# A change to a kernel

A Trainium2 kernel in raw Bass. Each change is traced through the code before it is run; then its result is given, and at the end why.

## The inputs

From the reference program:

~~~python
D_MODEL = 1024
BATCH = 1
SEQ = 512
DEPTH = 1
MEM_LEN = 256
MEM_HEADS = 4
MEM_HEAD_DIM = D_MODEL // 8
RET_HEADS = 4
RET_QK_DIM = D_MODEL // 8
RET_V_DIM = D_MODEL // 4
RET_CHUNK = 128
ROPE_BASE = 10000.0
POOL_WINDOWS = (2, 4, 8, 16)
POOL_GROUP = D_MODEL // 8
POOL_WIDTH = POOL_GROUP * len(POOL_WINDOWS)
FFN_HIDDEN = 4 * D_MODEL
N_BRANCHES = 3
EPS = 1e-6
RET_QK_W = RET_HEADS * RET_QK_DIM
RET_V_W = RET_HEADS * RET_V_DIM
MEM_Q_W = MEM_HEADS * MEM_HEAD_DIM
COL_SIZES = (RET_QK_W, RET_QK_W, RET_V_W, RET_V_W, POOL_WIDTH, MEM_Q_W, N_BRANCHES * D_MODEL)
COL_SPLITS = tuple(int(s) for s in np.cumsum(COL_SIZES)[:-1])
IN_PROJ_W = int(sum(COL_SIZES))
kernel_name = "hybrid_retention_pool_memory_encoder"
_drawn_inputs = setup_inputs
def setup_inputs(seed: int = 0) -> dict:
    key = jax.random.key(seed)
    ks = jax.random.split(key, 20)
    f32 = jnp.float32
    def dense(k, shape, fan_in):
        return jax.random.normal(k, shape, f32) * (fan_in ** -0.5)
    base = 1.0 - 2.0 ** (-5.0 - jnp.arange(RET_HEADS, dtype=f32))
    base_logit = jnp.log(base) - jnp.log1p(-base)
    decay_logit = base_logit[None, None, :] + 0.05 * jax.random.normal(ks[3], (DEPTH, 2, RET_HEADS), f32)
    return {
        "x": jax.random.normal(ks[0], (BATCH, SEQ, D_MODEL), f32),
        "mem": jax.random.normal(ks[1], (BATCH, MEM_LEN, D_MODEL), f32),
        "w_in": dense(ks[2], (DEPTH, D_MODEL, IN_PROJ_W), D_MODEL),
        "ret_decay_logit": decay_logit,
        "w_ret_o": dense(ks[4], (DEPTH, RET_V_W, D_MODEL), RET_V_W),
        "w_pool_grp": dense(ks[5], (DEPTH, len(POOL_WINDOWS), POOL_GROUP, POOL_GROUP), POOL_GROUP),
        "pool_scale": 1.0 + 0.1 * jax.random.normal(ks[6], (DEPTH, POOL_WIDTH), f32),
        "w_pool_o": dense(ks[7], (DEPTH, POOL_WIDTH, D_MODEL), POOL_WIDTH),
        "w_mem_kv": dense(ks[8], (DEPTH, D_MODEL, 2 * MEM_Q_W), D_MODEL),
        "w_mem_o": dense(ks[9], (DEPTH, MEM_Q_W, D_MODEL), MEM_Q_W),
        "w_out": dense(ks[10], (DEPTH, D_MODEL, D_MODEL), D_MODEL),
        "w_ff1": dense(ks[11], (DEPTH, D_MODEL, FFN_HIDDEN), D_MODEL),
        "w_ff2": dense(ks[12], (DEPTH, FFN_HIDDEN, D_MODEL), FFN_HIDDEN),
        "norm1_g": 1.0 + 0.05 * jax.random.normal(ks[13], (DEPTH, D_MODEL), f32),
        "norm2_g": 1.0 + 0.05 * jax.random.normal(ks[14], (DEPTH, D_MODEL), f32),
        "mem_norm_g": 1.0 + 0.05 * jax.random.normal(ks[15], (D_MODEL,), f32),
        "final_norm_g": 1.0 + 0.05 * jax.random.normal(ks[16], (D_MODEL,), f32),
    }
def setup_inputs(seed=0):
    import zlib
    import numpy as np
    out = dict(_drawn_inputs(seed))
    spreads = {}
    factors = {'mem_norm_g': 8.0, 'pool_scale': 4.135, 'norm2_g': 3.112}
    for name, (base, spread) in spreads.items():
        noise = np.random.default_rng([zlib.crc32(name.encode()), seed]).standard_normal(out[name].shape)
        drawn = base * np.exp(spread * noise) if base else spread * noise
        out[name] = __import__('jax').numpy.asarray(drawn.astype(out[name].dtype))
    for name, factor in factors.items():
        out[name] = (out[name] * factor).astype(out[name].dtype)
    return out
~~~

## The kernel

This version passes the check below. Parts that the changes do not touch are left out, as marked.

~~~python
from contextlib import ExitStack
import numpy as np
import concourse.bass as bass
from concourse import mybir
FP32 = mybir.dt.float32
FP32R = mybir.dt.float32r
ALU = mybir.AluOpType
ACT = mybir.ActivationFunctionType
AX = mybir.AxisListType
P = 128
D = 1024
S = 512
KD = D // P
TT = S // P
M = 256
MT = M // P
HEADS = 4
VD = 256
POOL_WINDOWS = (2, 4, 8, 16)
PAD = max(POOL_WINDOWS) // 2
HIDDEN = 4 * D
N_BRANCHES = 3
EPS = 1e-6
QK_SCALE = float(P) ** -0.5
BLOCK = 1024
RING = 5
DEPTH = 4
AHEAD = 3
KB = 1024
COL_Q, COL_K, COL_V, COL_G = 0, 512, 1024, 2048
COL_POOL, COL_MQ, COL_GATES = 3072, 3584, 4096
REACH = S - P
SPAN = REACH + S
# ... lines 34 to 75 left out
        elif kind in fixed:
# ... lines 77 to 87 left out
LAST_TURN = ("ret_t", HEADS - 1)
BLOCK_STEPS = ("mem_k", "mem_v", "mem_q", "pool", "q", "k", "v", "g")
LATE = 16 * 8
class Tally:
    def __init__(self):
        self.n = 0
    def next(self):
        self.n += 1
        return self.n
def slot_of(n, merge_first, merge_blocks):
    if merge_first <= n < merge_first + merge_blocks:
        return (n - merge_first) % 5
    return n % 4
def encoder_kernel(nc, x, mem, w_in, ret_decay_logit, w_ret_o, w_pool_grp, pool_scale, w_pool_o,
# ... lines 102 to 104 left out
    MERGE_BLOCKS = 5 * KD
    OUT0 = MERGE0 + MERGE_BLOCKS
    FFN0 = OUT0 + KD
    HALF = HIDDEN // P // 2
    GROUP = HALF // 2
    FFN_HALF_BLOCKS = HALF + 2 * GROUP
    BLOCKS = FFN0 + 2 * FFN_HALF_BLOCKS
    slots = [slot_of(n, MERGE0, MERGE_BLOCKS) for n in range(BLOCKS)]
    loads = [slots[:n + 1].count(slots[n]) for n in range(BLOCKS)]
    FF1_BANKS = ((0, 1), (2, 3))
    FF2_BANKS = (((2, 3, 4, 5), (6, 7, 0, 1)), ((4, 5, 6, 7), (0, 1, 2, 3)))
    used_merge = list(USED_A)
    used_out = [u + (KD if b < 6 else 0) for b, u in enumerate(used_merge)]
    used_ffn = list(used_out)
    for b, n in ((0, KD // 2), (1, KD // 2), (6, KD + 1), (7, KD)):
        used_ffn[b] += n
    ff1_uses, ffn_uses, at_now = [], [], list(used_ffn)
    for half in range(2):
        ff1_uses.append([at_now[b] for b in FF1_BANKS[half]])
# ... lines 124 to 131 left out
    with ctx:
        BASE = 16512
        def at(name, kb, shape, dtype=FP32):
            size = int(np.prod(shape[1:])) * 4
            assert BASE + kb * KB + size <= 229344, name
            return nc.alloc_sbuf_tensor_at(name, shape, dtype, offset=int(BASE + kb * KB))
        def sem(name):
            return ctx.enter_context(nc.semaphore(name))
        h_hi, h_lo = at("h_hi", 0, [P, KD, S], FP32R), at("h_lo", 16, [P, KD, S], FP32R)
        w_hi = [at(f"w_hi{s}", 32 + 4 * s, [P, BLOCK], FP32R) for s in range(RING)]
        w_lo = [at(f"w_lo{s}", 52 + 4 * s, [P, BLOCK], FP32R) for s in range(RING)]
# ... lines 143 to 167 left out
        mrg_hi, mrg_lo = at("mrg_hi", 156, [P, KD, S], FP32R), at("mrg_lo", 172, [P, KD, S], FP32R)
        ident = at("ident", 188, [P, P])
# ... lines 170 to 172 left out
        gain_x, gain_mem = at("gain_x", 197, [P, D]), at("gain_mem", 201, [P, D])
        gain_rows, ones_row = at("gain_rows", 16, [1, 2, D]), at("ones_row", 24, [1, P])
        sig = [at("sig_ret", 189, [P, S]), at("sig_pool", 191, [P, S]), at("sig_mem", 193, [P, S])]
        x_cols = [at(f"x_cols{s}", 197 + 2 * s, [P, TT, P]) for s in range(4)]
        sumsq, square = at("sumsq", 205, [P, S]), [at("square0", 2, [P, S]), at("square1", 4, [P, S])]
        h2_hi, h2_lo = at("h2_hi", 92, [P, KD, S], FP32R), at("h2_lo", 108, [P, KD, S], FP32R)
        x1T, x1 = at("x1T", 124, [P, KD, S]), at("x1", 140, [P, TT, D])
        hid_hi, hid_lo = at("hid_hi", 0, [P, HALF, S], FP32R), at("hid_lo", 156, [P, HALF, S], FP32R)
        relu = [at("relu0", 189, [P, S]), at("relu1", 191, [P, S])]
        relu2 = [at("relu2_0", 193, [P, S]), at("relu2_1", 195, [P, S])]
        gain_f = at("gain_f", 197, [P, D])
        y = [at(f"y{t}", 92 + 4 * t, [P, D]) for t in range(TT)]
        x2g = at("x2g", 108, [P, TT, S])
        taken = [0]
        def tiny(name, n):
            taken[0] += n
            assert taken[0] <= 192
            return at(name, 207 + (taken[0] - n) * 4 / KB, [P, n])
        ssq, msq, rms = tiny("ssq", 8), tiny("msq", 8), tiny("rms", 8)
        minus_half, mean_col = tiny("minus_half", 8), tiny("mean_col", 8)
        logit, lg_work, exp_abs = tiny("logit", 8), tiny("lg_work", 8), tiny("exp_abs", 8)
        lg_z, lg_z2, log_g = tiny("lg_z", 8), tiny("lg_z2", 8), tiny("log_g", 8)
        pscale, gain2 = tiny("pscale", 8), tiny("gain2", 8)
# ... lines 196 to 198 left out
        inv_ms, half_mean = tiny("inv_ms", 8), tiny("half_mean", 8)
        bank = [ctx.enter_context(nc.psum_tensor(f"bank{b}", [P, S], FP32)) for b in range(8)]
# ... lines 201 to 203 left out
        gains_spread, gains_copied = sem("gains_spread"), sem("gains_copied")
        grp_rounded, grp_split, mix_done = sem("grp_rounded"), sem("grp_split"), sem("mix_done")
        raw_in = [sem(f"raw_in{s}") for s in range(RING)]
        x_cols_in = [sem(f"x_cols_in{s}") for s in range(4)]
        stored, slots_cleared = sem("stored"), sem("slots_cleared")
        hi_split, lo_split = sem("hi_split"), sem("lo_split")
        blocks_done = sem("blocks_done")
        bank_free = [sem(f"bank_free{b}") for b in range(8)]
        hi_written = sem("hi_written")
        to_round = sem("to_round")
        consts_set = sem("consts_set")
        squares_summed, msq_set, rms_set = sem("squares_summed"), sem("msq_set"), sem("rms_set")
# ... lines 216 to 227 left out
        ret_turned, ret_ready = sem("ret_turned"), sem("ret_ready")
        sigmoid_g = sem("sigmoid_g")
        merged_ready = sem("merged_ready")
        x_turned, x1_turned, square_set, sumsq_set = sem("x_turned"), sem("x1_turned"), sem("square_set"), sem("sumsq_set")
        h2_ready, hid_ready = sem("h2_ready"), sem("hid_ready")
        ms_done = sem("ms_done")
        half_sums, tokens_done = sem("half_sums"), sem("tokens_done")
        y_ready = [sem("y_ready0"), sem("y_ready1")]
        vec_step, pool_step = sem("vec_step"), sem("pool_step")
# ... lines 237 to 242 left out
        out_v = w_out.rearrange("l (k p) n -> (l p) k n", p=P)
        ff1_v = w_ff1.rearrange("l (k p) n -> (l p) k n", p=P)
        ff2_v = w_ff2.rearrange("l (k p) n -> (l p) k n", p=P)
        x_v = x.rearrange("b (t p) d -> (b p) t d", p=P)
        mem_v = mem.rearrange("b (t p) d -> (b p) t d", p=P)
        y_v = out.rearrange("b (t p) d -> (b p) t d", p=P)
        def r32(ap):
            return ap.bitcast(FP32)
        block = ctx.enter_context(nc.Block())
        @block.sync
        def _(sp):
            def load(n, view, k0, k1, col, width, turn=0):
                if n >= DEPTH:
                    sp.wait_ge(lo_split, turn + n - DEPTH + 1)
                    if not isinstance(turn, int):
                        sp.sem_inc(slots_cleared, 1)
                sp.dma_start(w_raw[slots[n]][:, :].rearrange("p (k n) -> p k n", n=width),
                             view[:, k0:k1, bass.ds(col, width)]).then_inc(raw_in[slots[n]], 16)
# ... lines 261 to 291 left out
            def load_gates(m, shift, turn):
                for b in range(N_BRANCHES):
                    load(MERGE0 + 5 * shift + b, w_in_v, 0, KD, COL_GATES + b * D + m * P, P, turn)
                load(MERGE0 + 5 * shift + 3, ret_o_v, 0, KD, m * P, P, turn)
            def load_pool_mem(m, turn):
                n = MERGE0 + 4
                sp.wait_ge(lo_split, turn + n - DEPTH + 1)
                if not isinstance(turn, int):
                    sp.sem_inc(slots_cleared, 1)
                raw = w_raw[slots[n]]
                sp.dma_start(raw[:, 0:S].rearrange("p (k n) -> p k n", n=P),
                             pool_o_v[:, :, bass.ds(m * P, P)]).then_inc(raw_in[slots[n]], 16)
                sp.dma_start(raw[:, S:BLOCK].rearrange("p (k n) -> p k n", n=P),
                             mem_o_v[:, :, bass.ds(m * P, P)]).then_inc(raw_in[slots[n]], 16)
            load_gates(0, 0, 0)
            sp.wait_ge(ret_ready, KD)
            with sp.Fori(0, KD - 1) as m:
                load_pool_mem(m, 5 * m)
                load_gates(m + 1, 1, 5 * m)
            load_pool_mem(KD - 1, 5 * (KD - 1))
            for s in range(4):
                sp.dma_start(x_cols[s][:, :, :], x_v[:, :, s * P:(s + 1) * P]).then_inc(x_cols_in[s], 16)
            for m in range(KD):
                load(OUT0 + m, out_v, 0, KD, m * P, P)
                if m >= 4:
                    sp.wait_ge(x_turned, m - 3)
                    sp.dma_start(x_cols[m - 4][:, :, :], x_v[:, :, m * P:(m + 1) * P]).then_inc(x_cols_in[m - 4], 16)
            for half in range(2):
                n0 = FFN0 + half * FFN_HALF_BLOCKS
                with sp.Fori(0, HALF // 4) as q:
                    for jj in range(4):
                        load(n0 + jj, ff1_v, 0, KD, q * (4 * P) + (half * HALF + jj) * P, P, 4 * q)
                if half == 0:
                    sp.wait_ge(x_turned, KD)
                    sp.dma_start(gain_f[:, :], final_norm_g.rearrange("(a n) -> a n", a=1).broadcast_to([P, D]))\
                        .then_inc(gain_in, 16)
                for f in range(2):
# ... lines 329 to 331 left out
            for t in range(TT):
                sp.wait_ge(y_ready[0], t + 1)
                sp.wait_ge(y_ready[1], t + 1)
                sp.dma_start(y_v[:, t, :], y[t][:, :]).then_inc(stored, 16)
            sp.wait_ge(stored, 16 * TT)
        @block.tensor
        def _(pe):
            def three(out_ap, wh, wl, xh, xl, first, last):
                pe.matmul(out_ap, wh, xh, start=first, stop=False)
                pe.matmul(out_ap, wh, xl, start=False, stop=False)
                return pe.matmul(out_ap, wl, xh, start=False, stop=last)
            def project(s, out_ap, x_hi, x_lo, tiles, w0=0, tiles_ready=None, before=0):
                for k in range(tiles):
                    if tiles_ready is not None:
                        pe.wait_ge(tiles_ready, before + k + 1)
                    c = slice((w0 + k) * P, (w0 + k + 1) * P)
                    last = three(out_ap, w_hi[s][:, c], w_lo[s][:, c], x_hi[:, k, :], x_lo[:, k, :],
                                 k == 0, k == tiles - 1)
                return last
            def free(b, uses):
                if uses:
                    pe.wait_ge(bank_free[b], uses)
            def read_out(kind, i):
                for b, uses in banks_of[kind, i]:
                    pe.wait_ge(bank_free[b], uses + 1)
            def turn_back_head(i, banks):
                read_out("ret_v", i)
                for c in range(2):
                    for t in range(TT):
                        last = pe.transpose(bank[banks[c][0]][:, t * P:(t + 1) * P],
                                            o_nat[:, t, c * P:(c + 1) * P], ident[:, :])
                    last.then_inc(ret_turned, 1)
            def spread_gain(g, c):
                pe.wait_ge(gain_row_in[g], 16)
                if g:
                    pe.wait_ge(gains_copied, c + 1)
                pe.matmul(bank[c][:, :], ones_row[:, :], gain_rows[:, g, c * S:(c + 1) * S],
                          start=True, stop=True).then_inc(gains_spread, 1)
            pe.wait_ge(consts_set, 3)
            spread_gain(0, 0)
            spread_gain(0, 1)
            spread_gain(1, 0)
# ... lines 374 to 479 left out
            def merge_tile(m, first=False):
                for g in range(N_BRANCHES):
                    pe.wait_ge(lo_split, 5 * m + MERGE0 + g + 1)
                    pe.wait_ge(bank_free[g], m + used_merge[g])
                    project(g, bank[g][:, :], h_hi, h_lo, KD).then_inc(blocks_done, 1)
                    if first and g == 0:
                        for b, uses in banks_of[LAST_TURN]:
                            free(b, uses)
                        turn_back_head(HEADS - 1, banks_of[LAST_TURN])
                pe.wait_ge(lo_split, 5 * m + MERGE0 + 4)
                pe.wait_ge(bank_free[3], m + used_merge[3])
                pe.wait_ge(ret_ready, KD)
                project(3, bank[3][:, :], ret_hi, ret_lo, KD).then_inc(blocks_done, 1)
                pe.wait_ge(lo_split, 5 * m + MERGE0 + 5)
                pe.wait_ge(bank_free[4], m + used_merge[4])
                project(4, bank[4][:, :], pool_hi, pool_lo, 4)
                pe.wait_ge(bank_free[5], m + used_merge[5])
                project(4, bank[5][:, :], att_hi, att_lo, 4, 4).then_inc(blocks_done, 1)
            merge_tile(0, first=True)
            with pe.Fori(1, KD) as m:
                merge_tile(m)
            def turn_back(m):
                pe.wait_ge(bank_free[m % 2], used_out[m % 2] + m // 2 + 1)
                free(7, used_out[7] + m)
                for t in range(TT):
                    last = pe.transpose(bank[7][:, t * P:(t + 1) * P], x1T[:, m, t * P:(t + 1) * P], ident[:, :])
                last.then_inc(x1_turned, 1)
            for m in range(KD):
                pe.wait_ge(x_cols_in[m % 4], 16 * (m // 4 + 1))
                free(6, used_out[6] + m)
                for t in range(TT):
                    last = pe.transpose(bank[6][:, t * P:(t + 1) * P], x_cols[m % 4][:, t, :], ident[:, :])
                last.then_inc(x_turned, 1)
                pe.wait_ge(lo_split, OUT0 + m + 1)
                free(m % 2, used_out[m % 2] + m // 2)
                project(slots[OUT0 + m], bank[m % 2][:, :], mrg_hi, mrg_lo, KD,
                        tiles_ready=merged_ready if m == 0 else None, before=1).then_inc(blocks_done, 1)
                if m:
                    turn_back(m - 1)
            turn_back(KD - 1)
            uses = list(used_ffn)
            for half in range(2):
                n0 = FFN0 + half * FFN_HALF_BLOCKS
                pair = FF1_BANKS[half]
                with pe.Fori(0, HALF // 4) as q:
                    for jj in range(4):
                        b = pair[jj % 2]
                        pe.wait_ge(lo_split, 4 * q + n0 + jj + 1)
                        pe.wait_ge(bank_free[b], 2 * q + uses[b] + jj // 2)
                        project(slots[n0 + jj], bank[b][:, :], h2_hi, h2_lo, KD,
                                tiles_ready=h2_ready if half == jj == 0 else None).then_inc(blocks_done, 1)
                for b in pair:
                    uses[b] += HALF // 2
                if half == 0:
                    pe.wait_ge(sumsq_set, KD - 1)
                    free(6, used_out[6] + KD)
                    for t in range(TT):
                        last = pe.matmul(bank[6][:, t:t + 1], sumsq[:, t * P:(t + 1) * P], mean_col[:, 0:1],
                                         start=True, stop=True)
                    last.then_inc(ms_done, 1)
                for f in range(2):
                    four = FF2_BANKS[half][f]
                    for b in four:
                        free(b, uses[b])
                        uses[b] += 1
                    def add_block(g, t):
                        s, tok = slots[n0 + HALF + f * GROUP + g], slice(t * P, (t + 1) * P)
                        for kk in range(2):
                            k, c = 2 * g + kk, slice(kk * S, (kk + 1) * S)
                            last = three(bank[four[t]][:, :], hid_hi[:, k, tok], hid_lo[:, k, tok],
                                         w_hi[s][:, c], w_lo[s][:, c], k == 0, k == HALF - 1)
                        return last
# ... lines 552 to 565 left out
        def _(act):
            act.preload_act_table(ACT.Exp)
            rounds = Tally()
            def split(n, per=0, i=0):
                s = slots[n]
                act.wait_ge(raw_in[s], 32 * i + 32 if s == RING - 1 else 16 * i + 16 * loads[n])
                if n >= DEPTH:
                    act.wait_ge(blocks_done, per * i + n - DEPTH + 1)
                act.activation(w_hi[s][:, :], w_raw[s][:, :], ACT.Copy).then_inc(hi_split, 1)
            def round_to(dst, src, scale=1.0):
                act.activation(dst, src, ACT.Copy, scale=scale).then_inc(hi_written, 1)
            def square_rows(s):
                act.wait_ge(stage_in[s], 16)
                if s:
                    act.wait_ge(squares_summed, s)
                act.activation(square_junk[:, :], stage[s][:, :], ACT.Square,
                               accum_out=ssq[:, s:s + 1]).then_inc(squares_summed, 1)
            def turn_back_head(i, banks):
                for c, (b, uses) in enumerate(banks):
                    act.wait_ge(bank_free[b], uses + 1)
                    round_to(ret_hi[:, 2 * i + c, :], (work_a, work_c)[c][:, :])
            def copy_gain(g, c):
                act.wait_ge(gains_spread, 2 * g + c + 1)
                act.activation((gain_mem, gain_x)[g][:, c * S:(c + 1) * S], bank[c][:, :], ACT.Copy)\
                    .then_inc(gains_copied, 1)
# ... lines 591 to 688 left out
            def merge_tile(m, first=False):
                for g in range(N_BRANCHES):
                    split(MERGE0 + AHEAD + g, 5, m)
                    act.wait_ge(blocks_done, 5 * m + MERGE0 + g + 1)
                    if g == 0:
                        act.wait_ge(merged_ready, m + 1)
                    act.activation(sig[g][:, :], bank[g][:, :], ACT.Sigmoid).then_inc(bank_free[g], 1)
                    if first and g == 0:
                        turn_back_head(HEADS - 1, banks_of[LAST_TURN])
                split(MERGE0 + AHEAD + 3, 5, m)
                split(MERGE0 + AHEAD + 4, 5, m)
                act.wait_ge(to_round, m + rounds.n + 1)
                round_to(mrg_hi[:, bass.ds(m, 1), :], sig[0][:, :].rearrange("p (a s) -> p a s", a=1))
            merge_tile(0, first=True)
            with act.Fori(1, KD) as m:
                merge_tile(m)
            rounds.n += KD
            act.wait_ge(blocks_done, OUT0)
            def back(m):
                act.wait_ge(x1_turned, m + 1)
                act.activation(x1[:, :, m * P:(m + 1) * P], bank[7][:, :].rearrange("p (t n) -> p t n", n=P),
                               ACT.Copy).then_inc(bank_free[7], 1)
            for m in range(KD):
                split(OUT0 + m + AHEAD)
                act.wait_ge(x_turned, m + 1)
                act.activation(x1T[:, m, :], bank[6][:, :], ACT.Copy).then_inc(bank_free[6], 1)
                if m:
                    back(m - 1)
                act.wait_ge(bank_free[m % 2], used_out[m % 2] + m // 2 + 1)
                if m >= 3:
                    act.wait_ge(sumsq_set, m - 2)
                act.activation((square[m % 2] if m else sumsq)[:, :], x1T[:, m, :], ACT.Square).then_inc(square_set, 1)
                round_to(h2_hi[:, m, :], x1T[:, m, :], gain2[:, m:m + 1])
            back(KD - 1)
            act.wait_ge(sumsq_set, KD - 1)
            for half in range(2):
                n0 = FFN0 + half * FFN_HALF_BLOCKS
                pair = FF1_BANKS[half]
                with act.Fori(0, HALF // 4) as q:
                    for jj in range(4):
                        b = pair[jj % 2]
                        split(n0 + jj + AHEAD, 4, q)
                        act.wait_ge(blocks_done, 4 * q + n0 + jj + 1)
                        act.activation(relu[jj % 2][:, :], bank[b][:, :], ACT.Relu).then_inc(bank_free[b], 1)
                        act.wait_ge(to_round, 4 * q + rounds.n + jj + 1)
# ... lines 734 to 736 left out
                for f in range(2):
                    for g in range(GROUP):
                        n = n0 + HALF + f * GROUP + g
                        if n + AHEAD < BLOCKS:
                            split(n + AHEAD)
                    if half == 1:
                        for t in range(TT):
                            b = FF2_BANKS[half][f][t]
                            act.wait_ge(bank_free[b], ffn_uses[half][f][t] + 1)
                            if 4 * f + t:
                                act.wait_ge(half_sums, 4 * f + t)
                            act.activation(relu[t % 2][:, :], x1[:, t, f * S:(f + 1) * S], ACT.Square,
                                           accum_out=ssq[:, 4 * f + t:4 * f + t + 1]).then_inc(half_sums, 1)
                            if f == 1:
                                act.wait_ge(rms_set, MT + TT + t + 1)
# ... lines 752 to 754 left out
        def _(dve):
            rounded, steps = Tally(), Tally()
            def link(ins):
                ins.then_inc(vec_step, 1)
                dve.wait_ge(vec_step, steps.next())
            def past(counter, value):
                if value > 0:
                    dve.wait_ge(counter, value)
            def split(n, per=0, i=0):
                s = slots[n]
                dve.wait_ge(hi_split, per * i + n + 1)
                dve.tensor_tensor(w_lo[s][:, :], w_raw[s][:, :], r32(w_hi[s][:, :]), ALU.subtract)\
                    .then_inc(lo_split, 1)
            def rest(dst, src, hi, scale=None):
                dve.wait_ge(hi_written, rounded.next())
                if scale is None:
                    return dve.tensor_tensor(dst, src, r32(hi), ALU.subtract)
                return dve.scalar_tensor_tensor(out=dst, in0=src, scalar=scale, in1=r32(hi),
                                                op0=ALU.mult, op1=ALU.subtract)
            def mean_square(s):
                dve.wait_ge(squares_summed, s + 1)
                dve.tensor_scalar(msq[:, s:s + 1], ssq[:, s:s + 1], 1.0 / D, EPS, ALU.mult, ALU.add)\
                    .then_inc(msq_set, 1)
            def norm_rows(s, gain, copied):
                dve.wait_ge(rms_set, s + 1)
                dve.wait_ge(gains_copied, copied)
                dve.scalar_tensor_tensor(out=stage[s][:, :], in0=stage[s][:, :], scalar=rms[:, s:s + 1],
                                         in1=gain[:, :], op0=ALU.mult, op1=ALU.mult).then_inc(normed, 1)
# ... lines 783 to 799 left out
            def window_means(i):
                dve.wait_ge(sums_done, i + 1)
                past(mixed, i)
                link(dve.tensor_tensor(work_a[:, :], sums[i % 2][:, PAD:PAD + S], counts[:, i, :], ALU.mult))
                dve.tensor_tensor(work_a[:, :], work_a[:, :], padded[i % 2][:, PAD:PAD + S], ALU.subtract)\
                    .then_inc(to_round, 1)
                rest(mix_lo[i % 2][:, :], work_a[:, :], mix_hi[i % 2][:, :]).then_inc(mixed, 1)
# ... lines 807 to 940 left out
            def merge_tile(m, hi_before, first=False):
                if first:
                    split(MERGE0 + AHEAD)
                    turn_back_head(HEADS - 1, banks_of[LAST_TURN])
                for g in range(1 if first else 0, 4):
                    split(MERGE0 + AHEAD + g, 5, m)
                for g in range(N_BRANCHES):
                    if g < 2:
                        dve.wait_ge(blocks_done, 5 * m + MERGE0 + 4 + g)
                    dve.wait_ge(bank_free[g], m + used_merge[g] + 1)
                    dve.tensor_tensor(sig[g][:, :], sig[g][:, :], bank[3 + g][:, :], ALU.mult)\
                        .then_inc(bank_free[3 + g], 1)
                    if g == 0:
                        split(MERGE0 + AHEAD + 4, 5, m)
                for g in (0, 1):
                    dve.wait_ge(bank_free[3 + g], m + used_merge[3 + g] + 1)
                dve.tensor_tensor(sig[0][:, :], sig[0][:, :], sig[1][:, :], ALU.add).then_inc(vec_step, 1)
                dve.wait_ge(vec_step, m + chain0 + 1)
                dve.wait_ge(bank_free[5], m + used_merge[5] + 1)
                dve.tensor_tensor(sig[0][:, :], sig[0][:, :], sig[2][:, :], ALU.add).then_inc(to_round, 1)
                dve.wait_ge(hi_written, m + hi_before + 1)
                dve.tensor_tensor(mrg_lo[:, bass.ds(m, 1), :], sig[0][:, :].rearrange("p (a s) -> p a s", a=1),
                                  r32(mrg_hi[:, bass.ds(m, 1), :]), ALU.subtract).then_inc(merged_ready, 1)
            merge_tile(0, rounded.n + 2, first=True)
            with dve.Fori(1, KD) as m:
                merge_tile(m, rounded.n)
            steps.n += KD
            rounded.n += KD
            for m in range(KD):
                split(OUT0 + m + AHEAD)
                dve.wait_ge(bank_free[6], used_out[6] + m + 1)
                dve.wait_ge(blocks_done, OUT0 + m + 1)
                dve.tensor_tensor(x1T[:, m, :], bank[m % 2][:, :], x1T[:, m, :], ALU.add)\
                    .then_inc(bank_free[m % 2], 1)
                rest(h2_lo[:, m, :], x1T[:, m, :], h2_hi[:, m, :], gain2[:, m:m + 1]).then_inc(h2_ready, 1)
            def last_half(t):
                dve.wait_ge(rms_set, MT + TT + t + 1)
                dve.scalar_tensor_tensor(out=y[t][:, S:D], in0=x1[:, t, S:D], scalar=rms[:, t:t + 1],
                                         in1=gain_f[:, S:D], op0=ALU.mult, op1=ALU.mult).then_inc(y_ready[1], 1)
            for half in range(2):
                n0 = FFN0 + half * FFN_HALF_BLOCKS
                pair = FF1_BANKS[half]
                with dve.Fori(0, HALF // 4) as q:
                    for jj in range(4):
# ... lines 985 to 990 left out
                        dve.tensor_tensor(hid_lo[:, bass.ds(4 * q + jj, 1), :],
                                          relu2[jj % 2][:, :].rearrange("p (a s) -> p a s", a=1),
                                          r32(hid_hi[:, bass.ds(4 * q + jj, 1), :]), ALU.subtract)\
                            .then_inc(hid_ready, 1)
                rounded.n += HALF
                if half == 0:
                    dve.wait_ge(ms_done, 1)
                    dve.tensor_scalar(msq[:, 0:4], bank[6][:, 0:4], EPS, None, ALU.add).then_inc(bank_free[6], 1)
                    dve.wait_ge(bank_free[6], used_out[6] + KD + 1)
                    link(dve.reciprocal(inv_ms[:, 0:4], msq[:, 0:4]))
                    dve.wait_ge(bank_free[7], used_out[7] + KD)
                for f in range(2):
                    four, uses = FF2_BANKS[half][f], ffn_uses[half][f]
                    for g in range(GROUP):
# ... lines 1005 to 1011 left out
                            dve.tensor_tensor(x2g[:, g, :], x1[:, g, 0:S], gain_f[:, 0:S], ALU.mult)
                        if half == f == 1 and g == TT:
                            link(dve.tensor_scalar(half_mean[:, 0:4], ssq[:, 0:4], 1.0 / D, EPS, ALU.mult, ALU.add))
                    if half == 0 or f == 0:
                        dve.wait_ge(blocks_done, n0 + HALF + (f + 1) * GROUP)
                    for t in range(TT):
                        if half == f == 1:
# ... lines 1019 to 1032 left out
        @block.gpsimd
        def _(pool):
            pool.memset(minus_half[:, :], -0.5).then_inc(consts_set, 1)
            pool.memset(mean_col[:, :], 1.0 / D).then_inc(consts_set, 1)
            pool.memset(ones_row[:, :], 1.0).then_inc(consts_set, 1)
            pool.wait_ge(consts_set, 3)
            def inv_sqrt(dst, src, width):
                return pool.tensor_tensor(dst, src, minus_half[:, 0:width], ALU.pow)
            for s in range(MT + TT):
                pool.wait_ge(msq_set, s + 1)
                inv_sqrt(rms[:, s:s + 1], msq[:, s:s + 1], 1).then_inc(rms_set, 1)
                if s == 1:
                    pool.wait_ge(hi_split, 1)
                    pool.tensor_tensor(w_lo[slots[0]][:, :], w_raw[slots[0]][:, :], r32(w_hi[slots[0]][:, :]),
                                       ALU.subtract).then_inc(lo_split, 1)
            for b, uses in banks_of["turn", MT + 2] + banks_of["turn", MT + 3]:
                pool.wait_ge(bank_free[b], uses + 1)
            for p in padded:
                pool.memset(p[:, :], 0.0).then_inc(pads_set, 1)
            added = 0
            for kind, i, n, banks in STEPS:
                if kind in ("q", "k"):
                    turn = 2 * i + (kind == "k")
                    pool.wait_ge(halves_swapped, turn + 1)
                    if turn:
                        pool.wait_ge(qk_ready, turn)
                    pool.tensor_tensor(work_b[:, :], swapped[:, :], sin[:, :], ALU.mult).then_inc(sin_done, 1)
                elif kind == "pool":
                    b, uses = banks[0]
                    pool.wait_ge(bank_free[b], uses + 1)
                    if i:
                        pool.wait_ge(mixed, i)
                    width = S + 2 * PAD
                    p, dst, src = padded[i % 2], sums[0], sums[1]
                    ins = pool.tensor_tensor(dst[:, 1:width], p[:, 1:width], p[:, 0:width - 1], ALU.add)
                    lo, hi, reach = 1, width, 1
                    for _ in range(i):
                        ins.then_inc(pool_step, 1)
                        added += 1
                        pool.wait_ge(pool_step, added)
                        src, dst = dst, src
                        lo, hi = lo + reach, hi - reach
                        ins = pool.tensor_tensor(dst[:, lo:hi], src[:, lo + reach:hi + reach],
                                                 src[:, lo - reach:hi - reach], ALU.add)
                        reach *= 2
                    ins.then_inc(sums_done, 1)
                elif kind == "ret_v":
                    pool.wait_ge(var_set, i + 1)
                    inv_sqrt(ret_rstd[:, 0:4], ret_var[:, 0:4], 4).then_inc(rstd_set, 1)
            for m in range(1, KD):
                pool.wait_ge(square_set, m + 1)
                if m > 1:
                    pool.wait_ge(sumsq_set, m - 1)
                pool.tensor_tensor(sumsq[:, :], sumsq[:, :], square[m % 2][:, :], ALU.add).then_inc(sumsq_set, 1)
            for t in range(TT):
                pool.wait_ge(msq_set, MT + TT + t + 1)
                inv_sqrt(rms[:, t:t + 1], msq[:, t:t + 1], 1).then_inc(rms_set, 1)
_INS = ["x", "mem", "w_in", "ret_decay_logit", "w_ret_o", "w_pool_grp", "pool_scale", "w_pool_o",
        "w_mem_kv", "w_mem_o", "w_out", "w_ff1", "w_ff2", "norm1_g", "norm2_g", "mem_norm_g",
# ... lines 1092 to 1107 left out
def kernel(**inputs):
# ... lines 1109 to 1113 left out
    for name, a in {**given, **shape_tables()}.items():
        arrays[f"in_{name}"] = a
        args.append(nc.dram_tensor(f"in_{name}", a.shape, mybir.dt.from_np(a.dtype), kind="ExternalInput").ap())
    out = nc.dram_tensor("out", (1, S, D), FP32, kind="ExternalOutput").ap()
# ... lines 1118 to 1121 left out
~~~

## The check

Each version is built for the chip and then run in the instruction-level simulator with its race detector on. The run must end, and the outputs must be finite and agree with the reference within bounds. A version can fail by a data race, a semaphore race, a deadlock, NaN or inf, wrong values, a read of memory that it has not written, or a refusal by the build. The simulator fills memory that was never written with NaN and refuses most reads of bytes that still belong to an earlier tile.

## Change 1, to the kernel above

~~~diff
--- before.py
+++ after.py
@@ -113,11 +113,17 @@
     loads = [slots[:n + 1].count(slots[n]) for n in range(BLOCKS)]
     FF1_BANKS = ((0, 1), (2, 3))
     FF2_BANKS = (((2, 3, 4, 5), (6, 7, 0, 1)), ((4, 5, 6, 7), (0, 1, 2, 3)))
+    OUT_GROUPS, OUT_COLS = 4, D // 4
+    OUT_BANKS, X1_BANKS = ((6, 7, 0, 1), (4, 5), (0, 1), (6, 7)), (2, 3)
     used_merge = list(USED_A)
     used_out = [u + (KD if b < 6 else 0) for b, u in enumerate(used_merge)]
-    used_ffn = list(used_out)
-    for b, n in ((0, KD // 2), (1, KD // 2), (6, KD + 1), (7, KD)):
-        used_ffn[b] += n
+    out_uses, used_ffn = [], list(used_out)
+    for q in range(OUT_GROUPS):
+        out_uses.append({b: used_ffn[b] for b in OUT_BANKS[q]})
+        for b in OUT_BANKS[q]:
+            used_ffn[b] += TT // len(OUT_BANKS[q])
+    for b in X1_BANKS:
+        used_ffn[b] += OUT_GROUPS
     ff1_uses, ffn_uses, at_now = [], [], list(used_ffn)
     for half in range(2):
         ff1_uses.append([at_now[b] for b in FF1_BANKS[half]])
@@ -173,12 +179,11 @@
         gain_x, gain_mem = at("gain_x", 197, [P, D]), at("gain_mem", 201, [P, D])
         gain_rows, ones_row = at("gain_rows", 16, [1, 2, D]), at("ones_row", 24, [1, P])
         sig = [at("sig_ret", 189, [P, S]), at("sig_pool", 191, [P, S]), at("sig_mem", 193, [P, S])]
-        x_cols = [at(f"x_cols{s}", 197 + 2 * s, [P, TT, P]) for s in range(4)]
-        sumsq, square = at("sumsq", 205, [P, S]), [at("square0", 2, [P, S]), at("square1", 4, [P, S])]
         h2_hi, h2_lo = at("h2_hi", 92, [P, KD, S], FP32R), at("h2_lo", 108, [P, KD, S], FP32R)
-        x1T, x1 = at("x1T", 124, [P, KD, S]), at("x1", 140, [P, TT, D])
+        x1 = at("x1", 140, [P, TT, D])
         hid_hi, hid_lo = at("hid_hi", 0, [P, HALF, S], FP32R), at("hid_lo", 156, [P, HALF, S], FP32R)
         relu = [at("relu0", 189, [P, S]), at("relu1", 191, [P, S])]
+        x1_squares = at("x1_squares", 189, [P, D])
         relu2 = [at("relu2_0", 193, [P, S]), at("relu2_1", 195, [P, S])]
         gain_f = at("gain_f", 197, [P, D])
         y = [at(f"y{t}", 92 + 4 * t, [P, D]) for t in range(TT)]
@@ -189,7 +194,7 @@
             assert taken[0] <= 192
             return at(name, 207 + (taken[0] - n) * 4 / KB, [P, n])
         ssq, msq, rms = tiny("ssq", 8), tiny("msq", 8), tiny("rms", 8)
-        minus_half, mean_col = tiny("minus_half", 8), tiny("mean_col", 8)
+        minus_half = tiny("minus_half", 8)
         logit, lg_work, exp_abs = tiny("logit", 8), tiny("lg_work", 8), tiny("exp_abs", 8)
         lg_z, lg_z2, log_g = tiny("lg_z", 8), tiny("lg_z2", 8), tiny("log_g", 8)
         pscale, gain2 = tiny("pscale", 8), tiny("gain2", 8)
@@ -204,7 +209,7 @@
         gains_spread, gains_copied = sem("gains_spread"), sem("gains_copied")
         grp_rounded, grp_split, mix_done = sem("grp_rounded"), sem("grp_split"), sem("mix_done")
         raw_in = [sem(f"raw_in{s}") for s in range(RING)]
-        x_cols_in = [sem(f"x_cols_in{s}") for s in range(4)]
+        x_in = sem("x_in")
         stored, slots_cleared = sem("stored"), sem("slots_cleared")
         hi_split, lo_split = sem("hi_split"), sem("lo_split")
         blocks_done = sem("blocks_done")
@@ -228,9 +233,7 @@
         ret_turned, ret_ready = sem("ret_turned"), sem("ret_ready")
         sigmoid_g = sem("sigmoid_g")
         merged_ready = sem("merged_ready")
-        x_turned, x1_turned, square_set, sumsq_set = sem("x_turned"), sem("x1_turned"), sem("square_set"), sem("sumsq_set")
-        h2_ready, hid_ready = sem("h2_ready"), sem("hid_ready")
-        ms_done = sem("ms_done")
+        out_done, x1_turned, hid_ready = sem("out_done"), sem("x1_turned"), sem("hid_ready")
         half_sums, tokens_done = sem("half_sums"), sem("tokens_done")
         y_ready = [sem("y_ready0"), sem("y_ready1")]
         vec_step, pool_step = sem("vec_step"), sem("pool_step")
@@ -309,20 +312,19 @@
                 load_pool_mem(m, 5 * m)
                 load_gates(m + 1, 1, 5 * m)
             load_pool_mem(KD - 1, 5 * (KD - 1))
-            for s in range(4):
-                sp.dma_start(x_cols[s][:, :, :], x_v[:, :, s * P:(s + 1) * P]).then_inc(x_cols_in[s], 16)
             for m in range(KD):
-                load(OUT0 + m, out_v, 0, KD, m * P, P)
-                if m >= 4:
-                    sp.wait_ge(x_turned, m - 3)
-                    sp.dma_start(x_cols[m - 4][:, :, :], x_v[:, :, m * P:(m + 1) * P]).then_inc(x_cols_in[m - 4], 16)
+                q, b = m // 2, m % 2
+                load(OUT0 + m, out_v, 4 * b, 4 * b + 4, q * OUT_COLS, OUT_COLS)
+                if m == 4:
+                    sp.wait_ge(blocks_done, OUT0)
+                    for t in range(TT):
+                        sp.dma_start(x1[:, t, :], x_v[:, t, :]).then_inc(x_in, 16)
             for half in range(2):
                 n0 = FFN0 + half * FFN_HALF_BLOCKS
                 with sp.Fori(0, HALF // 4) as q:
                     for jj in range(4):
                         load(n0 + jj, ff1_v, 0, KD, q * (4 * P) + (half * HALF + jj) * P, P, 4 * q)
                 if half == 0:
-                    sp.wait_ge(x_turned, KD)
                     sp.dma_start(gain_f[:, :], final_norm_g.rearrange("(a n) -> a n", a=1).broadcast_to([P, D]))\
                         .then_inc(gain_in, 16)
                 for f in range(2):
@@ -340,10 +342,10 @@
                 pe.matmul(out_ap, wh, xh, start=first, stop=False)
                 pe.matmul(out_ap, wh, xl, start=False, stop=False)
                 return pe.matmul(out_ap, wl, xh, start=False, stop=last)
-            def project(s, out_ap, x_hi, x_lo, tiles, w0=0, tiles_ready=None, before=0):
+            def project(s, out_ap, x_hi, x_lo, tiles, w0=0, tile_ready=None):
                 for k in range(tiles):
-                    if tiles_ready is not None:
-                        pe.wait_ge(tiles_ready, before + k + 1)
+                    if tile_ready is not None:
+                        pe.wait_ge(*tile_ready(k))
                     c = slice((w0 + k) * P, (w0 + k + 1) * P)
                     last = three(out_ap, w_hi[s][:, c], w_lo[s][:, c], x_hi[:, k, :], x_lo[:, k, :],
                                  k == 0, k == tiles - 1)
@@ -367,7 +369,7 @@
                     pe.wait_ge(gains_copied, c + 1)
                 pe.matmul(bank[c][:, :], ones_row[:, :], gain_rows[:, g, c * S:(c + 1) * S],
                           start=True, stop=True).then_inc(gains_spread, 1)
-            pe.wait_ge(consts_set, 3)
+            pe.wait_ge(consts_set, 2)
             spread_gain(0, 0)
             spread_gain(0, 1)
             spread_gain(1, 0)
@@ -498,25 +500,49 @@
             merge_tile(0, first=True)
             with pe.Fori(1, KD) as m:
                 merge_tile(m)
-            def turn_back(m):
-                pe.wait_ge(bank_free[m % 2], used_out[m % 2] + m // 2 + 1)
-                free(7, used_out[7] + m)
+            def out_part(q, t, b):
+                s, tok = slots[OUT0 + 2 * q + b], slice(t * P, (t + 1) * P)
+                four = len(OUT_BANKS[q]) == TT
+                dst, c0 = bank[OUT_BANKS[q][t if four else t // 2]], 0 if four else (t % 2) * OUT_COLS
+                for kk in range(4):
+                    k, c = 4 * b + kk, slice(kk * OUT_COLS, (kk + 1) * OUT_COLS)
+                    if q == t == 0:
+                        pe.wait_ge(merged_ready, k + 2)
+                    last = three(dst[:, c0:c0 + OUT_COLS], mrg_hi[:, k, tok], mrg_lo[:, k, tok],
+                                 w_hi[s][:, c], w_lo[s][:, c], k == 0, k == KD - 1)
+                if t == TT - 1:
+                    last.then_inc(blocks_done, 1)
+                elif b == 1:
+                    last.then_inc(out_done, 1)
+            def turn_x1(q):
+                for b in X1_BANKS:
+                    free(b, used_out[b] + q)
                 for t in range(TT):
-                    last = pe.transpose(bank[7][:, t * P:(t + 1) * P], x1T[:, m, t * P:(t + 1) * P], ident[:, :])
-                last.then_inc(x1_turned, 1)
-            for m in range(KD):
-                pe.wait_ge(x_cols_in[m % 4], 16 * (m // 4 + 1))
-                free(6, used_out[6] + m)
-                for t in range(TT):
-                    last = pe.transpose(bank[6][:, t * P:(t + 1) * P], x_cols[m % 4][:, t, :], ident[:, :])
-                last.then_inc(x_turned, 1)
-                pe.wait_ge(lo_split, OUT0 + m + 1)
-                free(m % 2, used_out[m % 2] + m // 2)
-                project(slots[OUT0 + m], bank[m % 2][:, :], mrg_hi, mrg_lo, KD,
-                        tiles_ready=merged_ready if m == 0 else None, before=1).then_inc(blocks_done, 1)
-                if m:
-                    turn_back(m - 1)
-            turn_back(KD - 1)
+                    four = len(OUT_BANKS[q]) == TT
+                    b = OUT_BANKS[q][t if four else t // 2]
+                    pe.wait_ge(bank_free[b], out_uses[q][b] + (1 if four else t % 2 + 1))
+                    for c in range(2):
+                        f = q * OUT_COLS + c * P
+                        last = pe.transpose(bank[X1_BANKS[c]][:, t * P:(t + 1) * P], x1[:, t, f:f + P], ident[:, :])
+                        if t == TT - 1:
+                            last.then_inc(x1_turned, 1)
+            for q in range(OUT_GROUPS):
+                for b in OUT_BANKS[q]:
+                    free(b, out_uses[q][b])
+                for b in range(2) if q == 0 else ():
+                    pe.wait_ge(lo_split, OUT0 + b + 1)
+                    for t in range(TT):
+                        out_part(q, t, b)
+                for t in range(TT) if q else ():
+                    for b in range(2):
+                        if t == 0:
+                            pe.wait_ge(lo_split, OUT0 + 2 * q + b + 1)
+                        out_part(q, t, b)
+                    if t == 0:
+                        turn_x1(q - 1)
+            turn_x1(OUT_GROUPS - 1)
+            def h2_tile(k):
+                return bank_free[X1_BANKS[k % 2]], used_out[X1_BANKS[k % 2]] + k // 2 + 1
             uses = list(used_ffn)
             for half in range(2):
                 n0 = FFN0 + half * FFN_HALF_BLOCKS
@@ -527,16 +553,9 @@
                         pe.wait_ge(lo_split, 4 * q + n0 + jj + 1)
                         pe.wait_ge(bank_free[b], 2 * q + uses[b] + jj // 2)
                         project(slots[n0 + jj], bank[b][:, :], h2_hi, h2_lo, KD,
-                                tiles_ready=h2_ready if half == jj == 0 else None).then_inc(blocks_done, 1)
+                                tile_ready=h2_tile if half == jj == 0 else None).then_inc(blocks_done, 1)
                 for b in pair:
                     uses[b] += HALF // 2
-                if half == 0:
-                    pe.wait_ge(sumsq_set, KD - 1)
-                    free(6, used_out[6] + KD)
-                    for t in range(TT):
-                        last = pe.matmul(bank[6][:, t:t + 1], sumsq[:, t * P:(t + 1) * P], mean_col[:, 0:1],
-                                         start=True, stop=True)
-                    last.then_inc(ms_done, 1)
                 for f in range(2):
                     four = FF2_BANKS[half][f]
                     for b in four:
@@ -704,23 +723,17 @@
                 merge_tile(m)
             rounds.n += KD
             act.wait_ge(blocks_done, OUT0)
-            def back(m):
-                act.wait_ge(x1_turned, m + 1)
-                act.activation(x1[:, :, m * P:(m + 1) * P], bank[7][:, :].rearrange("p (t n) -> p t n", n=P),
-                               ACT.Copy).then_inc(bank_free[7], 1)
-            for m in range(KD):
-                split(OUT0 + m + AHEAD)
-                act.wait_ge(x_turned, m + 1)
-                act.activation(x1T[:, m, :], bank[6][:, :], ACT.Copy).then_inc(bank_free[6], 1)
-                if m:
-                    back(m - 1)
-                act.wait_ge(bank_free[m % 2], used_out[m % 2] + m // 2 + 1)
-                if m >= 3:
-                    act.wait_ge(sumsq_set, m - 2)
-                act.activation((square[m % 2] if m else sumsq)[:, :], x1T[:, m, :], ACT.Square).then_inc(square_set, 1)
-                round_to(h2_hi[:, m, :], x1T[:, m, :], gain2[:, m:m + 1])
-            back(KD - 1)
-            act.wait_ge(sumsq_set, KD - 1)
+            def round_h2(q):
+                for c in range(2):
+                    k = 2 * q + c
+                    act.wait_ge(x1_turned, k + 1)
+                    round_to(h2_hi[:, k, :], bank[X1_BANKS[c]][:, :], gain2[:, k:k + 1])
+            for q in range(OUT_GROUPS):
+                split(OUT0 + 2 * q + AHEAD)
+                if q:
+                    round_h2(q - 1)
+                split(OUT0 + 2 * q + 1 + AHEAD)
+            round_h2(OUT_GROUPS - 1)
             for half in range(2):
                 n0 = FFN0 + half * FFN_HALF_BLOCKS
                 pair = FF1_BANKS[half]
@@ -739,6 +752,12 @@
                         n = n0 + HALF + f * GROUP + g
                         if n + AHEAD < BLOCKS:
                             split(n + AHEAD)
+                        if half == f == 0 and g < TT:
+                            act.wait_ge(squares_summed, MT + TT + g)
+                            act.activation(x1_squares[:, :], x1[:, g, :], ACT.Square,
+                                           accum_out=ssq[:, g:g + 1]).then_inc(squares_summed, 1)
+                    if half == f == 0:
+                        act.wait_ge(squares_summed, MT + TT + TT)
                     if half == 1:
                         for t in range(TT):
                             b = FF2_BANKS[half][f][t]
@@ -966,13 +985,28 @@
                 merge_tile(m, rounded.n)
             steps.n += KD
             rounded.n += KD
-            for m in range(KD):
-                split(OUT0 + m + AHEAD)
-                dve.wait_ge(bank_free[6], used_out[6] + m + 1)
-                dve.wait_ge(blocks_done, OUT0 + m + 1)
-                dve.tensor_tensor(x1T[:, m, :], bank[m % 2][:, :], x1T[:, m, :], ALU.add)\
-                    .then_inc(bank_free[m % 2], 1)
-                rest(h2_lo[:, m, :], x1T[:, m, :], h2_hi[:, m, :], gain2[:, m:m + 1]).then_inc(h2_ready, 1)
+            def rest_h2(q):
+                for c in range(2):
+                    k = 2 * q + c
+                    rest(h2_lo[:, k, :], bank[X1_BANKS[c]][:, :], h2_hi[:, k, :], gain2[:, k:k + 1])\
+                        .then_inc(bank_free[X1_BANKS[c]], 1)
+            for q in range(OUT_GROUPS):
+                split(OUT0 + 2 * q + AHEAD)
+                if q:
+                    rest_h2(q - 1)
+                split(OUT0 + 2 * q + 1 + AHEAD)
+                four = len(OUT_BANKS[q]) == TT
+                for t in range(TT):
+                    if q == t == 0:
+                        dve.wait_ge(x_in, 16 * TT)
+                    if t < TT - 1:
+                        dve.wait_ge(out_done, (TT - 1) * q + t + 1)
+                    else:
+                        dve.wait_ge(blocks_done, OUT0 + 2 * q + 2)
+                    b, c0 = OUT_BANKS[q][t if four else t // 2], 0 if four else (t % 2) * OUT_COLS
+                    part = x1[:, t, q * OUT_COLS:(q + 1) * OUT_COLS]
+                    dve.tensor_tensor(part, bank[b][:, c0:c0 + OUT_COLS], part, ALU.add).then_inc(bank_free[b], 1)
+            rest_h2(OUT_GROUPS - 1)
             def last_half(t):
                 dve.wait_ge(rms_set, MT + TT + t + 1)
                 dve.scalar_tensor_tensor(out=y[t][:, S:D], in0=x1[:, t, S:D], scalar=rms[:, t:t + 1],
@@ -993,12 +1027,6 @@
                                           r32(hid_hi[:, bass.ds(4 * q + jj, 1), :]), ALU.subtract)\
                             .then_inc(hid_ready, 1)
                 rounded.n += HALF
-                if half == 0:
-                    dve.wait_ge(ms_done, 1)
-                    dve.tensor_scalar(msq[:, 0:4], bank[6][:, 0:4], EPS, None, ALU.add).then_inc(bank_free[6], 1)
-                    dve.wait_ge(bank_free[6], used_out[6] + KD + 1)
-                    link(dve.reciprocal(inv_ms[:, 0:4], msq[:, 0:4]))
-                    dve.wait_ge(bank_free[7], used_out[7] + KD)
                 for f in range(2):
                     four, uses = FF2_BANKS[half][f], ffn_uses[half][f]
                     for g in range(GROUP):
@@ -1012,6 +1040,10 @@
                             dve.tensor_tensor(x2g[:, g, :], x1[:, g, 0:S], gain_f[:, 0:S], ALU.mult)
                         if half == f == 1 and g == TT:
                             link(dve.tensor_scalar(half_mean[:, 0:4], ssq[:, 0:4], 1.0 / D, EPS, ALU.mult, ALU.add))
+                    if half == f == 0:
+                        dve.wait_ge(squares_summed, MT + TT + TT)
+                        link(dve.tensor_scalar(msq[:, 0:4], ssq[:, 0:4], 1.0 / D, EPS, ALU.mult, ALU.add))
+                        link(dve.reciprocal(inv_ms[:, 0:4], msq[:, 0:4]))
                     if half == 0 or f == 0:
                         dve.wait_ge(blocks_done, n0 + HALF + (f + 1) * GROUP)
                     for t in range(TT):
@@ -1033,9 +1065,8 @@
         @block.gpsimd
         def _(pool):
             pool.memset(minus_half[:, :], -0.5).then_inc(consts_set, 1)
-            pool.memset(mean_col[:, :], 1.0 / D).then_inc(consts_set, 1)
             pool.memset(ones_row[:, :], 1.0).then_inc(consts_set, 1)
-            pool.wait_ge(consts_set, 3)
+            pool.wait_ge(consts_set, 2)
             def inv_sqrt(dst, src, width):
                 return pool.tensor_tensor(dst, src, minus_half[:, 0:width], ALU.pow)
             for s in range(MT + TT):
@@ -1079,11 +1110,6 @@
                 elif kind == "ret_v":
                     pool.wait_ge(var_set, i + 1)
                     inv_sqrt(ret_rstd[:, 0:4], ret_var[:, 0:4], 4).then_inc(rstd_set, 1)
-            for m in range(1, KD):
-                pool.wait_ge(square_set, m + 1)
-                if m > 1:
-                    pool.wait_ge(sumsq_set, m - 1)
-                pool.tensor_tensor(sumsq[:, :], sumsq[:, :], square[m % 2][:, :], ALU.add).then_inc(sumsq_set, 1)
             for t in range(TT):
                 pool.wait_ge(msq_set, MT + TT + t + 1)
                 inv_sqrt(rms[:, t:t + 1], msq[:, t:t + 1], 1).then_inc(rms_set, 1)
~~~

### Trace

1. Diff in order.
 - Bank tables: `OUT_BANKS`, `X1_BANKS`, `out_uses`, `used_ffn`.
 - SBUF: `x_cols`, `sumsq`, `square`, `x1T`, `mean_col` go; `x1_squares` arrives at 189 KB.
 - Semaphores: `x_in`, `out_done` arrive; the `x_turned`, `square_set`, `sumsq_set`, `h2_ready`, `ms_done` family goes.
 - SP: out-projection loads become 4 k-tiles by 256 columns; x goes straight into `x1`; one wait before `gain_f` goes.
 - PE: `project` takes `tile_ready`; `consts_set` falls to 2; `out_part`, `turn_x1`, `h2_tile` arrive; the mean matmul goes.
 - ACT: `round_h2`; squares of `x1` into `ssq`.
 - DVE: `rest_h2`, in-place adds, `msq` from `ssq`.
 - Pool: one memset and the sumsq loop go.

2. Bank counts. q=0 adds 1 to each of 6,7,0,1; q=1 adds 2 to 4,5; q=2 adds 2 to 0,1; q=3 adds 2 to 6,7. Banks 2,3 get `OUT_GROUPS` = 4. Totals over `used_out`: banks 0,1,6,7 +3, banks 4,5 +2, banks 2,3 +4. DVE's add increments `bank_free[b]` once per t, and `rest_h2` once per q on banks 2 and 3: the same totals. FF1's `uses[0]` = `used_out[0]` + 3 therefore waits for both q=2 adds.

3. Arithmetic of the out projection. `load(OUT0+m, out_v, 4*b, 4*b+4, q*256, 256)` fills 4 x 256 = 1024 elements. `out_part` reads `kk*256`, with k = 4b+kk, and multiplies `mrg[:, k, tok]` as stationary: 128 tokens by 256 columns. `start` is at k=0 and `stop` at k=7. For q=0 the b=0 pass leaves four groups open, one each in banks 6,7,0,1. Could one clear another's bits? The Trainium skill's PSUM page limits the clear to one bank. For q≥1 both halves of a tile run before the next tile, so the start for t=1 clears only bits of a finished group; its data stays.

4. Merge readiness: `merged_ready, k + 2` at q=t=0 equals the old `before=1` plus k+1. b=0 covers k=0..3, b=1 covers 4..7, so all eight tiles are awaited before first use.

5. Counters. `out_done` rises at t=0,1,2 with b=1: three per q. DVE waits 3q+t+1, which for q=1 is 4,5,6. `blocks_done` rises at t=3 for each b. A block is last read at t=3 in both loop shapes, so the ring release is right. DVE's t=3 wait is `OUT0+2q+2`.

6. Can the ring deadlock? ACT `split(OUT0+4)` waits `blocks_done` OUT0+1, which q=0, b=0 supplies without any DVE add. DVE then splits OUT0+4, waits `x_in` 64 and adds. SP issued load OUT0+4 before its `blocks_done, OUT0` wait. PE at q=1 needs `lo_split` OUT0+4, given by DVE's first q=0 split (block OUT0+3). After t=0, `turn_x1(0)` waits for q=0's adds, already reachable. ACT q=1: split(OUT0+5) needs OUT0+2, then `round_h2(0)`, then split(OUT0+6) needs OUT0+3, which is PE t=3, b=0. PE has no further wait on the way there. Last trip: split(OUT0+10) needs OUT0+7; before it PE passes `turn_x1(2)`, fed by q=2's adds, which follow split(OUT0+8). No cycle.

7. Do DVE and PE meet in one PSUM bank? For q≥1 t=0 and t=1 share a bank, and PE does not wait for DVE's add of t=0 between them. DVE's q=1 adds, however, follow `split(OUT0+6)` on DVE, whose `hi_split` follows ACT's wait for `blocks_done` OUT0+3: PE has passed t=3, b=0. All writes to bank 4 are then complete. Bank 5 remains: the t=2 add waits `out_done` 6 only, while the 12 matmuls of t=3, b=1 write columns 256:512 of bank 5.

8. Continuing that: the bytes are disjoint, columns 0:256 read against 256:512 written, so no element is contested. No line orders the read after the writes. The PSUM page calls the same bank and quadrant in use at once a collision whatever the columns. In time, between the b=0 increment and the t=2 add lie ACT's 1024-element split (about 1 µs), DVE's 1024-element subtract (about 1.1 µs at one element per cycle) and two 256-element adds, near 3 µs. Twelve 256-column matmuls at the bf16 rate need 1.3 µs warm and 2.6 µs cold; the rate for these FP32R operands is not stated. Overlap is therefore unlikely but not excluded. It stays an open risk, repeated at q=2 (bank 1) and q=3 (bank 7).

9. X1 banks. `turn_x1(q)` waits `bank_free[2]`, `[3]` at `used_out + q`: after the last sigmoid for bank 2 and DVE's last product for bank 3, then after each `rest_h2`. Each transpose waits for its token's add through `out_uses` plus `(1 if four else t % 2 + 1)`. ACT reads after `x1_turned` 2q+c+1; DVE reads the same bank only after `hi_written`, so these two never overlap. `scalar_tensor_tensor` has one PSUM input and one SBUF input, which is legal. `h2_tile(7)` waits bank 3 at +4: `rest_h2(3)`.

10. `x1` at 140..156 KB is filled by DMA after `blocks_done` OUT0, so PE's merge reads are over; the names under those bytes are partly in omitted lines. The old ACT writes there used that same threshold. Four DMAs share `x_in`, and DVE waits for all 64, so no partial count is trusted.

11. `x1_squares` covers 189..193 KB, over `relu0` and `relu1`. Is relu still being read? ACT waits `to_round` for each FF1 tile, the last included; the line producing it is left out, though the wait places it after the square. `relu2` starts at 193. Successive squares wait `squares_summed` 6..9, and ACT waits 10 before later relu writes.

12. `ssq` columns 0:4 are rewritten long after the early `mean_square` reads. DVE waits `squares_summed` 10, links `msq`, then links `inv_ms`; this gives ssq/D + EPS as before. DVE's later writes to `x1` follow that wait, so ACT's squares see the unmodified residual. Half 1's `ssq` writes wait on DVE's `bank_free`, after the read.

13. Removed waits. `gain_f` lost `x_turned` with `x_cols` gone; SP is already past `lo_split` counts inside FF1. `consts_set` now has two producers and both printed waits ask for 2. The Pool loop and its consumers disappear together. `hi_written` still gets eight increments against eight `rest` calls, so `rounded` stays aligned.

14. Weighing: counts, values, lifetimes and progress all close. The riskiest new access is the t=2 add from bank 5 beside t=3's matmuls; the `hi_split` wait inside `split(OUT0+2*q+1+AHEAD)` holds it back behind PE's b=0 half, and its bytes are disjoint, but the last 12 matmuls stay unordered. A pass is expected, with a bank conflict as the main alternative.

Verdict before the run: it passes the check (chance of passing: 70 in 100).

### Result

The version failed with a data race.

~~~text
PsumBankConflict: PSUM bank conflict (core 0): DVE READ(bank5) and the earlier PE WRITE(bank5) both use PSUM bank 5, partitions 0-31, and nothing orders them: the earlier instruction is PE instruction #2704 and engine DVE is only synchronized with PE instructions through #2692.
Prior Instruction I-2813 :  PE Matmult out=[dt.float32@bank5_set+256:[[512, 128], [1, 256]]] in=[dt.float32r@w_hi3_54_set+768:[[1024, 128], [1, 256]], dt.float32r@mrg_lo_116_set+3968:[[4096, 128], [1, 128]]] start_tensor_calc=False stop_tensor_calc=True tile_size=(128, 128) tile_position=(0, 0)  update:S[blocks_done]++1
Current Instruction I-5815 : DVE TensorTensor wait:S[out_done]>=6 out=[dt.float32@x1_133_set+2304:[[4096, 128], [1, 256]]] in=[dt.float32@bank5_set:[[512, 128], [1, 256]], dt.float32@x1_133_set+2304:[[4096, 128], [1, 256]]] op=AluOpType.add  update:S[bank_free5]++1
~~~

## Trying a fix

Steps 7 and 8 found it. DVE I-5815 is the q=1, t=2 add, waiting `out_done` 6; PE #2704 (I-2813) ends the twelve t=3, b=1 matmuls after #2692, all in bank 5. The same wait serves q=2 and q=3, banks 1 and 7.

~~~diff
--- before.py
+++ after.py
@@ -1000,6 +1000,7 @@
                     if q == t == 0:
                         dve.wait_ge(x_in, 16 * TT)
-                    if t < TT - 1:
-                        dve.wait_ge(out_done, (TT - 1) * q + t + 1)
+                    ready = t if four else t | 1
+                    if ready < TT - 1:
+                        dve.wait_ge(out_done, (TT - 1) * q + ready + 1)
                     else:
                         dve.wait_ge(blocks_done, OUT0 + 2 * q + 2)
~~~

In a group with two tokens per bank, t=0 now waits `out_done` 3q+2 and t=2 waits `blocks_done` OUT0+2q+2, so both writes to the bank precede either read. Group 0 is unchanged. PE reaches t=3 needing only q-1's adds, `rest_h2(q-2)` and splits that DVE has already issued, so no cycle forms. No increment changes. The remaining risk is a fault hidden behind this one, likely in lifetimes set by left-out lines. Chance of passing: 86 in 100.

The patched version passed the check.

The run confirms that the patch cures the conflict; the patched version was not run on a chip. It gives up the overlap of the t=2 add with t=3's last matmuls in q=1, q=2 and q=3. The t=0 wait was already implied through `hi_split`, so it adds no new order. The forecast's "needing only q-1's adds" is false: `free(b, out_uses[q][b])` also needs q=0's adds for q=2 and q=3, which are earlier on DVE.

## Why change 1 failed

The deciding rule is the check's: two engines may not use one bank and quadrant with nothing ordering the two accesses, even at disjoint columns; the Trainium skill's PSUM page forbids such use at once. Before the change each tile had a whole bank, and DVE waited for `blocks_done` OUT0+m+1, raised by its last matmul.

On a chip, overlap would raise `PSUM_COLLISION` and spoil the read. Whether the roughly 3 µs of intervening work always avoids it is not settled (not run).

The trace in hindsight. Steps 7 and 8 reached the exact pair. The error is the weighing in steps 8 and 14. "No line orders the read after the writes" was answered by an estimate of time, "Overlap is therefore unlikely", and the forecast became a pass. The check fails accesses that nothing orders, bank conflicts included, so durations could not close it. The printed `dve.wait_ge(out_done, (TT - 1) * q + t + 1)` beside `t // 2` in the bank index pointed to the pair: the wait covers one tile, the bank holds two. For t=0 the `hi_split` wait supplies the missing order, as step 7 found; for t=2 nothing does.

The time estimate also leaned on a matmul rate that step 8 itself called unstated.

Step 8's repeats at q=2 (bank 1) and q=3 (bank 7) are sound by the same wait arithmetic, though the message names only bank 5. In the patched version all three groups take the `t | 1` wait.

To carry over. When a change packs two output tiles into one PSUM bank, check that, where the tiles share a quadrant, semaphores order the other engine's read of the first tile against every write of the second. For each of those writes, either the read waits for it, or it waits for the read. Disjoint columns and estimated durations do not stand in for that order.
